# A change to a kernel

A Trainium2 kernel in raw Bass. Each change is traced through the code before it is run; then its result is given, and at the end why.

## The inputs

From the reference program:

~~~python
D_MODEL = 1024
BATCH = 1
SEQ = 512
DEPTH = 1
CHUNK = 64
N_META = 16
BLOCK = math.gcd(N_META, CHUNK)
N_MIXERS = 2
N_LAYERS_A = (DEPTH + N_MIXERS - 1) // N_MIXERS
N_LAYERS_B = DEPTH // N_MIXERS
EPS = 1e-6
D_FF = 2816
A_HEADS = 8
A_DK = D_MODEL // 2 // A_HEADS
A_DV = D_MODEL // A_HEADS
A_CONV = 4
A_QK = A_HEADS * A_DK
A_V = A_HEADS * A_DV
A_COLS = 2 * A_QK + 2 * A_V + 2 * A_HEADS
B_HEADS = 8
B_DK = 128
B_DV = D_MODEL // B_HEADS
B_F = B_HEADS * B_DK
B_I = B_HEADS * B_DV
B_COLS = 2 * B_F + 2 * B_I
MLA_HEADS = 8
Q_LORA_RANK = 256
KV_LORA_RANK = 128
QK_NOPE_DIM = 64
QK_ROPE_DIM = 32
V_HEAD_DIM = 64
MLA_SCALE = (QK_NOPE_DIM + QK_ROPE_DIM) ** -0.5
Q_BLOCK = 128
RET_HEADS = 8
RET_HEAD_DIM = 64
RET_CHUNK = 128
D_MIX = MLA_HEADS * V_HEAD_DIM + RET_HEADS * RET_HEAD_DIM
ROPE_THETA = 10000.0
D_IN = sum(IN_SIZES)
SPLIT_POINTS = tuple(int(s) for s in np.cumsum(IN_SIZES)[:-1])
_drawn_inputs = setup_inputs
def setup_inputs(seed=0):
    out = dict(first_inputs(seed))
    for name, value in second_inputs(seed + 1).items():
        if name != "x":
            out[name + "_2"] = value
    return out
def setup_inputs(seed=0):
    import zlib
    import numpy as np
    out = dict(_drawn_inputs(seed))
    spreads = {}
    factors = {'a_conv_b': 3.867,
     'ffn1_norm_2': 8.0,
     'mix_norm_2': 5.395,
     'q_norm_2': 8.0,
     'kv_norm_2': 8.0,
     'ffn2_norm_2': 23.261}
    for name, (base, spread) in spreads.items():
        noise = np.random.default_rng([zlib.crc32(name.encode()), seed]).standard_normal(out[name].shape)
        drawn = base * np.exp(spread * noise) if base else spread * noise
        out[name] = __import__('jax').numpy.asarray(drawn.astype(out[name].dtype))
    for name, factor in factors.items():
        out[name] = (out[name] * factor).astype(out[name].dtype)
    return out
~~~

## The kernel

This version passes the check below. Parts that the changes do not touch are left out, as marked.

~~~python
from contextlib import ExitStack
import numpy as np
import concourse.bass as bass
from concourse import mybir
F32 = mybir.dt.float32
F32R = mybir.dt.float32r
I32 = mybir.dt.int32
ACT = mybir.ActivationFunctionType
ALU = mybir.AluOpType
AX_X = mybir.AxisListType.X
P = 128
D = 1024
KD = D // P
META = 16
SEQ = 512
TOK = META + SEQ
HALF = TOK // 2
DFF = 2816
KF = DFF // P
EPS = 1e-6
CH = SEQ // P
HEADS = 8
# ... lines 23 to 33 left out
RET_DIM = 64
RET = HEADS * RET_DIM
ROPE_THETA = 10000.0
NCONV = 4
HID_IN_XLO = 6
NFAST = KF - NCONV
# ... lines 40 to 45 stand in the diff
VEC = {}
_n = 0
# ... lines 48 to 59 left out
def constants():
# ... lines 61 to 67 left out
    def swap(name, rows, half):
        for m in rows:
            first = (m % (2 * half)) < half
# ... lines 71 to 86 left out
def program(nc, dram, out, stop=99):
    ctx = ExitStack()
    def sb(name, shape, dt=F32):
        return ctx.enter_context(nc.sbuf_tensor(name, shape, dt))
    def region(tensors):
        with ExitStack() as r:
            return {n: r.enter_context(nc.sbuf_tensor(n, s, dt)) for n, s, dt in tensors}
# ... lines 94 to 97 left out
    def sems(stage, names):
        return {n: ctx.enter_context(nc.semaphore(f"{stage}_{n}")) for n in names}
    hT = sb("hT", [P, KD * TOK])
# ... lines 101 to 105 left out
    wa = sb("wa", [P, 2 * TOK])
    wb = sb("wb", [P, 2 * TOK])
    sq = sb("sq", [P, 2 * TOK])
    acc = sb("acc", [P, TOK])
    rbc = sb("rbc", [P, TOK])
    vec = sb("vec", [P, NVEC])
    ident = sb("ident", [P, P])
    ones = sb("ones", [P, P])
    eps = sb("eps", [P, 1])
    halfpi = sb("halfpi", [P, 1])
    cell = sb("cell", [P, 4])
    rcol = sb("rcol", [P, CH + 1])
    small = sb("small", [P, 32])
    gateb = sb("gateb", [HEADS, 2])
    with ExitStack() as r:
        ybuf = r.enter_context(nc.sbuf_tensor("ybuf", [P, KD * TOK], F32))
    xhi = sb("xhi", [P, KD * TOK], F32R)
# ... lines 123 to 127 left out
    xlo = sb("xlo", [P, KD * TOK], F32R)
# ... lines 129 to 131 left out
    sqbuf = t["sqbuf"]
    VA = A_DV + 1
    m1 = [("qkT", [P, KD * TOK], F32), ("v", [P, CH, HEADS, VA], F32), ("v_meta", [META, HEADS, VA], F32),
          ("y", [P, KD * TOK], F32), ("E", [P, HEADS * SEQ], F32), ("tri", [P, P], F32),
          ("pairs", [HEADS, HEADS // 2 * P], F32), ("cols", [P, 4 * CH * HEADS], F32), ("kw", [P, CH, P], F32),
          ("qd", [P, 2, SEQ], F32), ("C", [P, CH, VA], F32), ("fade", [P, CH], F32), ("dn", [P, 2, CH], F32),
          ("ytok", [P, 4, SEQ], F32)]
    m1r = region([(n + "_r", shape, F32R) for n, shape, _ in m1])
    m1 = region(m1)
# ... lines 141 to 156 left out
    ps = ctx.enter_context(nc.psum_tensor("ps", [P, 8, 512], F32))
    def cols(n):
        return (0, TOK) if n == TOK else (META, SEQ)
    def tile(buf, k, n, start=0):
# ... lines 161 to 166 stand in the diff
        if n == TOK:
            return [(ps[:, b + c, 0:HALF], HALF * c, HALF) for c in range(2)]
        return [(ps[:, b, :], META, SEQ)]
    def gain(name, k):
        return vec[:, VEC[name] + k:VEC[name] + k + 1]
    def kcols(w, c0, n, k0=0, kn=KD):
        return w[k0 * P:(k0 + kn) * P, c0:c0 + n].rearrange("(k p) n -> p k n", p=P)
    FFN_PIECES = [[8, 9, 10, 11, 12, 13, 14, 15], [18, 19, 20, 21, 16, 17], [0, 1, 2, 3, 4, 5, 6, 7]]
    DOWN_UNITS = [(m, q) for q in range(len(FFN_PIECES)) for m in range(2)]
    DOWN_UNITS += [(m, q) for m in range(2, KD) for q in range(len(FFN_PIECES))]
    HID_ORDER = [k for piece in FFN_PIECES for k in piece]
    NU_UP, NU_DOWN = 2 * KF, KD * len(FFN_PIECES)
    NU_FFN = NU_UP + NU_DOWN
# ... lines 180 to 197 left out
    FFNS = [
        dict(gate=f_in[0], gc=0, up=f_in[0], uc=DFF, down=f_out[0], n=TOK, norm=("norm_gains", 0), post=8),
        dict(gate=f_in[1], gc=0, up=f_in[1], uc=DFF, down=f_out[1], n=SEQ, norm=("norm_gains", 32), post=40),
        dict(gate=dram["ffn1_w_gate_2"][0], gc=0, up=dram["ffn1_w_up_2"][0], uc=0, down=dram["ffn1_w_down_2"][0],
             n=SEQ, norm=("ffn1_norm_2", 0), post=None),
        dict(gate=dram["ffn2_w_gate_2"][0], gc=0, up=dram["ffn2_w_up_2"][0], uc=0, down=dram["ffn2_w_down_2"][0],
             n=SEQ, norm=("ffn2_norm_2", 0), post=None),
    ]
    U_M1 = NU_FFN
# ... lines 207 to 218 left out
    hi_done, lo_done, unit_done = (ctx.enter_context(nc.semaphore(n)) for n in ("hi_done", "lo_done", "unit_done"))
    def slot_view(buf, u, a, n):
# ... lines 221 to 227 stand in the diff
                   hi_S4=("w_hi", 6), hi_S3=("w_hi", 7), hi_A22=("w_hi", 10), m1_kept=("kept", 1), m5_kept=("kept", 2),
                   u2_kept=("kept", 3), S1=("w_sum", 1), S2=("w_sum", 2), S4=("w_sum", 3), S3=("w_sum", 4),
# ... lines 230 to 232 left out
    norm_s, out_s = sems("norm", NORM), sems("out", OUTP)
    res_s = sems("res", ["t_ready", "h_ready"])
    ffn_s = sems("ffn", ["gate_scaled", "silu_done", "banks_free", "hid", "hid_hi", "hid_ready",
# ... lines 236 to 252 stand in the diff
                        "state_ready", "num_done", "den_ready", "scaled", "y_turned", "y_ready", "y_hi", "y_split"])
    a2 = sems("mix2", ["const", "pos", "decay", "raw_ready", "swapped", "swap_used", "roped", "angle", "trig",
# ... lines 255 to 260 left out
    fin_s = sems("fin", ["t_ready", "turned", "kept_act", "stored"])
    steps = {e: ctx.enter_context(nc.semaphore(f"{e}_step")) for e in ("dve", "act")}
# ... lines 263 to 267 left out
    def load_ffn(sp, i):
        f = FFNS[i]
        u0 = f["u0"]
# ... lines 271 to 287 left out
        for j, (m, q) in enumerate(DOWN_UNITS):
            piece = FFN_PIECES[q]
# ... lines 290 to 344 left out
    def pool_lo(pool, u0, u1):
        def lo(u, r=0):
            pool.wait_ge(hi_done, SLOTS * r + (u + 1))
            pool.tensor_tensor(wlo[:, u % SLOTS, :], raw[:, u % SLOTS, :], whi[:, u % SLOTS, :].bitcast(F32),
                               ALU.subtract).then_inc(lo_done, 1)
        whole = (u1 - u0) // SLOTS
        if whole > 0:
            with pool.Fori(0, whole) as r:
                for j in range(SLOTS):
                    lo(u0 + j, r)
        for u in range(u0 + whole * SLOTS, u1):
            lo(u)
    def pool_res(pool, i, n):
# ... lines 358 to 363 stand in the diff
        pool.tensor_tensor(dec, dec, dec_back, ALU.mult).then_inc(a2["dec_ready"], 1)
    def pool_queries(pool, m):
# ... lines 366 to 368 left out
        if m >= 2:
            pool.wait_ge(a2["out_done"], m - 1)
# ... lines 371 to 375 left out
        pool.tensor_tensor(x, x, m2["qdec"][:, 2 * m + 1:2 * m + 2, :].broadcast_to([P, CH, P]), ALU.mult) \
            .then_inc(a2["qb_ready"], 1)
# ... lines 378 to 384 stand in the diff
                .then_inc(sem, by)
# ... lines 386 to 405 left out
        return u0 + NU_UP
    def prog_gpsimd(pool):
        pool_lo(pool, 0, AHEAD)
# ... lines 409 to 419 stand in the diff
        pool_lo(pool, U_M2 + 11 + AHEAD, U_M2 + 16 + AHEAD)
# ... lines 421 to 440 left out
    def split_to(act, last):
        while cursor[0] <= min(last + AHEAD, UNITS - 1):
            split_hi(act, cursor[0])
            cursor[0] += 1
    def act_root(act, i):
        at, n = r_at[i], R_TOK.get(i, SEQ)
        c0 = 0 if n == TOK else 1
        act.wait_ge(r_s["sums"], at["sums"] + 1)
        act.activation(rcol[:, c0:], ps[:, 7, c0:CH + 1], ACT.Sqrt, scale=1.0 / D, bias=eps[:, :]) \
           .then_inc(r_s["root"], 1)
# ... lines 451 to 461 stand in the diff
            act.wait_ge(source, offset + k + 1)
            act.activation(tile(xhi, k, n), tile(hT, k, n), ACT.Copy, scale=gain(name, g0 + k)) \
               .then_inc(s["hi_ready"], 1)
            if squares:
                act.activation(tile(sqbuf, k, n), tile(hT, k, n), ACT.Square).then_inc(s["sq_ready"], 1)
    def act_ffn(act, i):
        f, s, n = FFNS[i], fast_s, FFNS[i]["n"]
        c_s, c_at, u0 = ffn_s, ffn_at[i], f["u0"]
# ... lines 470 to 474 left out
        def x_hi(names, ready, wanted):
            for name, count_ in zip(names, wanted):
                act.wait_ge(ready, count_)
                act.activation(x_operand(xop, name, 0, n), x_operand(xop_f, name, 1, n), ACT.Copy) \
                   .then_inc(c_s["x_hi"], 1)
# ... lines 480 to 591 left out
        cursor[0] = u0 + NU_UP + AHEAD + 1
    def split_to_conv(act, u0, last):
# ... lines 594 to 614 stand in the diff
            split_to(act, u0 + m)
            if m >= 1:
# ... lines 617 to 624 left out
        act.activation(gc, gc, ACT.Ln, bias=ones[0:HEADS, 0:1]).then_inc(s["softplus"], 1)
        split_to(act, u0 + 9)
        act.wait_ge(s["rows_ready"], 4)
        act.activation(gc, gc, ACT.Exp, scale=-1.0).then_inc(s["rows_exp"], 1)
# ... lines 629 to 635 left out
        def decays(h):
            act.wait_ge(s["bc_done"], h + 1)
            for c in range(CH):
                act.activation(e_tile(h)[:, c * P:(c + 1) * P], ps[:, BC_BANK[h], c * P:(c + 1) * P], ACT.Exp,
                               bias=m1["cols"][:, c * HEADS + h:c * HEADS + h + 1]).then_inc(s["E_ready"], 1)
# ... lines 641 to 668 left out
        s, u0 = a2, U_M2
# ... lines 670 to 748 left out
        act.activation(inv, inv, ACT.Exp, scale=-0.5).then_inc(a2["rroot"], 1)
# ... lines 750 to 759 left out
        s, u0 = a3, U_M2 + 20
# ... lines 761 to 815 left out
    def prog_scalar(act):
# ... lines 817 to 838 left out
        split_to(act, U_M1)
        act_root(act, N1)
        act.dma_start(m1["tri"][:, :], dram["const"][:, CONST["tri"]]).then_inc(a1["const"], 16)
# ... lines 842 to 855 stand in the diff
        act_out(act, 3, SEQ, True, FFNS[2]["u0"] + NU_UP, 3, norm=(4, "mix_norm_2"))
        act.dma_start(m2["RS"][:, 0, :].bitcast(I32), dram["positions_2"].broadcast_to([P, SEQ])) \
# ... lines 858 to 877 left out
        for c in range(CH):
            for j in range(2):
                g = 2 * c + j
                act.wait_ge(fin_s["turned"], g + 1)
                act.activation(fin["otok"][:, c, j * 512:(j + 1) * 512], ps[:, g % 4, :], ACT.Copy,
                               scale=rcol[:, c + 1:c + 2]) \
# ... lines 884 to 888 left out
    def e_tile(h, buf=None):
        return (m1["E"] if buf is None else buf)[:, h * SEQ:(h + 1) * SEQ]
    def y_part(h):
        at = h // 2 + 4 * (h % 2)
        return [m1r["qkT_r"][:, at * TOK:at * TOK + SEQ], e_tile(h, m1r["E_r"])]
# ... lines 894 to 900 left out
    def done(i, name, st):
        (r, c), (sem, at) = st, FAST_AT[name]
        step = FAST[sem]
        value = fast_at[i][sem] + step * c + at
# ... lines 905 to 908 left out
        at = (2 * (FFNS[i]["u0"] % SLOTS) + MULTS.index(name)) % (2 * SLOTS)
# ... lines 910 to 913 left out
        return dict(A11=g[:, 0:512], A12=g[:, 512:1024], A21=w[:, 0:512], A22=w[:, 512:1024])
# ... lines 915 to 924 left out
        first = x_offset("A11" if k < 4 else "A12", 1) + (k % 4) * h
        second = (x_offset("S2", 0) if k < 4 else x_offset("S4", 1)) + (k % 4) * h
        step = second - first
        return xop_f[:, first:first + 2 * step].rearrange("p (a n) -> p a n", a=2)[:, :, 0:h]
    def hid_hi_tile(k, n):
        o, w = cols(n)
        at = HID_ORDER.index(k) * TOK + o
        return xop[:, at:at + w]
    def hid_lo_tile(k, n):
        o, w = cols(n)
        if k >= HID_IN_XLO:
            return hid_r[:, k * TOK + o:k * TOK + o + w]
        at = (KF + k) * TOK + o
        return xop[:, at:at + w]
# ... lines 939 to 993 left out
    def pt_tile(u, j):
# ... lines 995 to 1000 stand in the diff
        v.wait_ge(s["root"], at["root"] + 1)
        v.reciprocal(rcol[:, c0:], rcol[:, c0:]).then_inc(s["recip"], 1)
    def r_ready(v, i):
        v.wait_ge(r_s["ready"], r_at[i]["ready"] + (2 if i in R_TOK else 1))
    def lo_of_x(v, i, k, n, name, g0):
        v.wait_ge(norm_s["hi_ready"], norm_at[i]["hi_ready"] + k + 1)
# ... lines 1007 to 1012 stand in the diff
                v.wait_ge(steps["dve"], count)
            step_count["dve"] += 1
            return v.tensor_tensor(tile(sqbuf, a, n), tile(sqbuf, a, n), tile(sqbuf, b, n), ALU.add) \
                    .then_inc(steps["dve"], 1)
        if k % 2 == 1:
            v.wait_ge(norm_s["sq_ready"], norm_at[i]["sq_ready"] + k + 1)
            add(k - 1, k)
        if k % 4 == 3:
            add(k - 3, k - 1, step_count["dve"])
        if k == KD - 1:
            v.wait_ge(steps["dve"], step_count["dve"])
            v.memset(cell[:, 0:1], 0.0).then_inc(norm_s["summed"], 1)
    def dve_norm(v, i, n, name, g0, squares=False):
# ... lines 1026 to 1029 left out
    def dve_ffn(v, i, rms, name, g0):
        f, s, n = FFNS[i], fast_s, FFNS[i]["n"]
        c_s, c_at, u0 = ffn_s, ffn_at[i], f["u0"]
# ... lines 1033 to 1049 left out
        def scaled():
            for k in range(KD):
                ins = v.scalar_tensor_tensor(out=x_halves(k, n), scalar=gain(name, g0 + k),
                                             in0=hT[:, k * TOK + o:(k + 1) * TOK].rearrange("p (a n) -> p a n", a=2),
                                             in1=(rbc[:, :] if n == TOK else ps[:, 6, :]).rearrange("p (a n) -> p a n", a=2),
                                             op0=ALU.mult, op1=ALU.mult)
                if k % 4 == 3:
                    ins.then_inc(c_s["x_ready"], 1)
        def differences():
            part = lambda name: x_operand(xop_f, name, 1, n)
# ... lines 1060 to 1102 left out
        def lo(st, name):
            v.wait_ge(*done(i, "hi_" + name, st))
            if name == "S2":
                v.wait_ge(*done(i, "S4", st))
            v.tensor_tensor(operand(wlo, i, name), ps[:, 7, :] if name == "S1" else operand(stage, i, name),
                            operand(whi, i, name).bitcast(F32), ALU.subtract).then_inc(s["w_lo_dve"], 1)
# ... lines 1109 to 1197 left out
    def free_ffn(v):
        v.memset(cell[:, 0:1], 0.0).then_inc(ffn_s["banks_free"], 2)
    def free_sums(v, n):
        v.memset(tile(sq, 1, n), 0.0).then_inc(out_s["acc_done"], 1)
        v.memset(tile(acc, 0, n), 0.0).then_inc(out_s["acc_done"], 1)
# ... lines 1203 to 1230 stand in the diff
            r_ready(v, rms)
            r0 = tile(rbc, 0, n)
        else:
            v.wait_ge(r_s["spread"], r_at[rms]["spread"] + 1)
            r0 = ps[:, 6, :]
        v.tensor_tensor(tile(wa, 0, n), tile(value, 0, n), r0, ALU.mult).then_inc(s["t_ready"], 1)
        v.wait_ge(s["t_ready"], at["t_ready"] + 1)
        v.tensor_tensor(tile(hT, 0, n), tile(hT, 0, n), tile(wa, 0, n), ALU.add).then_inc(s["h_ready"], 1)
        if n == SEQ:
            r_ready(v, rms)
        for k in range(1, KD + 2):
            if k < KD:
                if k >= 2:
                    v.wait_ge(s["h_ready"], at["h_ready"] + k - 1)
                v.tensor_tensor(tile(wa, k % 2, n), tile(value, k, n), tile(rbc, 0, n), ALU.mult).then_inc(s["t_ready"], 1)
            if k >= 2:
                lo_of_x(v, norm, k - 2, n, name, g0)
    def dve_mlstm(v):
        s, u0 = a1, U_M1
# ... lines 1250 to 1291 left out
        last = chunks(gb[:, META:TOK])[:, 0:CH - 1, P - 1:P].broadcast_to([HEADS, CH - 1, P])
# ... lines 1293 to 1379 left out
            v.tensor_tensor(out[:, :, 0:CH - 1], num[:, :, :, 0:A_DV], r.broadcast_to([P, 2, CH - 1, A_DV]), ALU.mult)              .then_inc(s["scaled"], 1)
            for i in range(2):
                v.tensor_scalar(out[:, i, CH - 1], ps[:, 5 * i, 0:A_DV], dn[:, i, CH - 1:], None, ALU.mult)                  .then_inc(s["scaled"], 1)
# ... lines 1383 to 1436 left out
        s, u0 = a2, U_M2
# ... lines 1438 to 1445 left out
        def angles(j, co, si, first=0, last=8):
# ... lines 1447 to 1598 left out
        s, u0 = a3, U_M2 + 20
# ... lines 1600 to 1683 left out
    def prog_vector(v):
# ... lines 1685 to 1687 left out
        v.tensor_copy(vec[:, 0:NGAINS], ps[:, 5, 0:NGAINS]).then_inc(init["h_ready"], 1)
# ... lines 1689 to 1693 left out
            v.tensor_copy(hv[:, k, META:TOK], ps[:, k % 4, :]).then_inc(init["h_ready"], 1)
        v.wait_ge(init["turned"], KD + 3)
        v.tensor_copy(vec[:, NGAINS:], ps[:, 5, NGAINS:NVEC]).then_inc(init["h_ready"], 1)
# ... lines 1697 to 1701 left out
        dve_out(v, 0, TOK, ybuf, NU_UP, 3, gains=(8, 0.5))
        dve_rms(v, R0)
        dve_res(v, 0, TOK, ybuf, R0, 1, "norm_gains", 16)
        for k in range(1, KD):
            sum_square(v, 1, k, TOK)
# ... lines 1707 to 1726 stand in the diff
        dve_out(v, 3, SEQ, hT, FFNS[2]["u0"] + NU_UP, 3, add=0.5, norm=(4, "mix_norm_2"))
        dve_rms(v, N4)
# ... lines 1729 to 1737 left out
        for k in range(KD):
            v.wait_ge(out_s["v_ready"], out_at[5]["v_ready"] + k + 3)
            v.tensor_scalar(fin["fin"][:, k, :], tile(hT, k, SEQ), gain("final_norm_2", k), None, ALU.mult) \
# ... lines 1741 to 1748 stand in the diff
            for o, x in zip(outs, rhs):
                ins = pe.matmul(o, lhs[l], x[r], start=first and n == 0, stop=last and n == 2)
            n += 1
        return ins
    def w_tile(u, k, n=P, c0=0, width=P):
        return [w[:, u % SLOTS, k * n + c0:k * n + c0 + width] for w in (whi, wlo)]
    def x_cols(k, o, w):
        return [x[:, k * TOK + o:k * TOK + o + w] for x in (xhi, xlo)]
    def project(pe, b, n, u, norm=None, width=P, wn=P, before_last=None):
# ... lines 1758 to 1766 left out
    def column_sums(pe, sources, n):
        chunks = ([(0, 0)] if n == TOK else []) + [(c + 1, META + c * P) for c in range(CH)]
        for c, o in chunks:
            for q, (buf, o0) in enumerate(sources):
                ins = pe.matmul(ps[:, 7, c:c + 1], buf[:, o0 + o:o0 + o + P], ones[:, 0:1], start=q == 0,
                                stop=q == len(sources) - 1, skip_group_check=True)
        ins.then_inc(r_s["sums"], 1)
    def sum_out(pe, i, n):
# ... lines 1775 to 1780 stand in the diff
    def first_tiles(pe, norm, n, banks, units):
        for k in range(KD):
            pe.wait_ge(norm_s["x_ready"], norm_at[norm]["x_ready"] + k + 1)
            for b, u in zip(banks, units):
                if k == 0:
                    pe.wait_ge(lo_done, u + 1)
# ... lines 1787 to 1790 left out
    def spread(pe, rms):
        pe.wait_ge(r_s["recip"], r_at[rms]["recip"] + 1)
        if rms in R_TOK:
            pe.transpose(ps[:, 7, 16:16 + META], rcol[0:META, 0:1].broadcast_to([META, P]), ident[0:META, 0:META])
        for c in range(CH):
            ins = pe.transpose(ps[:, 6, c * P:(c + 1) * P], rcol[:, c + 1:c + 2].broadcast_to([P, P]), ident[:, :])
        ins.then_inc(r_s["spread"], 1)
    def pe_ffn(pe, i, norm, rms, acc_of=None):
        f, s, at, n, u0 = FFNS[i], ffn_s, ffn_at[i], FFNS[i]["n"], FFNS[i]["u0"]
        def unit(r, b, g, between=None):
            u = u0 + 2 * b + g
            pe.wait_ge(lo_done, r * 4 + (u + 1))
            pe.wait_ge(s["banks_free"], at["banks_free"] + r * 2 + (b + 1))
            p = pieces((4 * g + 2 * b) if n == TOK else (2 * g + b), n)
            for k in range(KD):
                if between is not None:
                    between(k)
                ins = product(pe, [o for o, _, _ in p], w_tile(u, k), [x_cols(k, o, w) for _, o, w in p],
                              k == 0, k == KD - 1)
            ins.then_inc(unit_done, 1)
        def operand(k):
            pe.wait_ge(norm_s["x_ready"], norm_at[norm]["x_ready"] + k + 1)
        def sums(k):
            if k == (1 if n == TOK else KD - 2):
                sum_norm(pe, norm, n)
            if n == TOK and k == KD - 3:
                spread(pe, rms)
# ... lines 1818 to 1824 stand in the diff
            unit(0, 1, 0, spreading)
        else:
            pe.wait_ge(s["banks_free"], at["banks_free"] + 1)
            first_tiles(pe, norm, n, (0, 4) if n == TOK else (0, 2), (u0, u0 + 1))
# ... lines 1829 to 1835 stand in the diff
        pe_fast(pe, i)
        u0 += NU_UP
        v_at = out_at[[0, 2, 3, 5][i]]["v_ready"]
        def tile_of(m, k, u):
            p = pieces(4 * (m % 2) if n == TOK else 4 + m % 2, n)
            hids = [hid_hi_tile(k, n), hid_lo_tile(k, n)]
# ... lines 1842 to 1847 stand in the diff
                pe.wait_ge(lo_done, u0 + 2 * q + m + 1)
            for k in piece:
                pe.wait_ge(s["hid_ready"], at["hid_ready"] + HID_ORDER.index(k) + 1)
                for m in range(2):
# ... lines 1852 to 1864 stand in the diff
        def multiply(name, bank_, start):
            w = [operand(buf, i, name) for buf in (whi, wlo)]
            x = [x_operand(xop, name, low, n) for low in range(2)]
            pe.wait_ge(c_s["x_lo"], c_at["x_lo"] + MULTS.index(name) + 1)
            for k in range(4):
                for q, (l, r) in enumerate(((0, 0), (0, 1), (1, 0))):
                    ins = pe.matmul(ps[:, bank_, 0:h], w[l][:, k * P:(k + 1) * P], x[r][:, k * h:(k + 1) * h],
                                    start=start and k == 0 and q == 0, stop=k == 3 and q == 2, skip_group_check=True)
            return ins
        def m4(st):
            r, c = st
            last = r is None and c == NFAST - 1
# ... lines 1877 to 1886 left out
        def body(st):
            r, c = st
            a, b, d = acc_banks(c)
            first = r is None and c == 0
# ... lines 1891 to 1924 left out
    def pe_mlstm(pe):
        s, u0 = a1, U_M1
# ... lines 1927 to 2082 left out
        numerators(3)
        out_units(2, 4)
# ... lines 2085 to 2096 stand in the diff
            pe.wait_ge(s["raw_ready"], r + 4)
            if r >= 2:
# ... lines 2099 to 2106 left out
        for e in range(12):
# ... lines 2108 to 2110 left out
            ready = 4 if e == 0 else None
# ... lines 2112 to 2231 left out
        s, u0 = a3, U_M2 + 20
# ... lines 2233 to 2360 left out
    def prog_tensor(pe):
# ... lines 2362 to 2372 left out
        for k in range(KD):
            if k >= 4:
                pe.wait_ge(init["h_ready"], k - 2)
# ... lines 2376 to 2379 left out
        pe.transpose(ps[:, 5, 0:NVEC], vrows[:, :], ident[0:NVEC, 0:NVEC]).then_inc(init["turned"], 1)
        pe.wait_ge(init["const"], 32)
        pe_ffn(pe, 0, 0, N0)
        sum_out(pe, 0, TOK)
# ... lines 2384 to 2396 stand in the diff
        pe_ffn(pe, 3, 5, N5, 4)
        sum_out(pe, 5, SEQ)
        for c in range(CH):
            for j in range(2):
# ... lines 2401 to 2403 left out
                for k in range(4):
                    pe.wait_ge(fin_s["t_ready"], 4 * j + k + 1)
# ... lines 2406 to 2430 left out
    for name, value in inputs.items():
# ... lines 2432 to 2442 left out
~~~

## The check

Each version is built for the chip and then run in the instruction-level simulator with its race detector on. The run must end, and the outputs must be finite and agree with the reference within bounds. A version can fail by a data race, a semaphore race, a deadlock, NaN or inf, wrong values, a read of memory that it has not written, or a refusal by the build. The simulator fills memory that was never written with NaN and refuses most reads of bytes that still belong to an earlier tile.

## Change 1, to the kernel above

~~~diff
--- before.py
+++ after.py
@@ -40,6 +40,9 @@
 SLOTS = 4
 UNIT = 1024
 STARTED = 1
+SPLIT = {1: 3, 2: 1}
+LAG = 3
+HW = SEQ // 2
 AHEAD = SLOTS - 1
 VEC_ROWS = [("norm_gains", 48), ("ffn1_norm_2", 8), ("mix_norm_2", 8), ("ffn2_norm_2", 8), ("final_norm_2", 8),
             ("q_norm_2", 2), ("kv_norm_2", 1), ("a_conv_b", 8), ("a_conv_w", 32)]
@@ -161,6 +164,14 @@
         o, w = cols(n)
         ap = buf[:, bass.ds(k * TOK + o, w)]
         return ap.rearrange("p (a n) -> p a n", a=2) if n == TOK else ap
+    def half_tile(buf, k, half):
+        o = k * TOK + META + HW * half
+        return buf[:, o:o + HW]
+    def part(buf, k, n, half):
+        return tile(buf, k, n) if half is None else half_tile(buf, k, half)
+    def out_steps(i):
+        s = SPLIT.get(i, 0)
+        return [(j, None) for j in range(KD - s)] + [(j, half) for half in range(2) for j in range(KD - s, KD)][:2 * s]
     def bank(b, n, rows=P):
         return ps[0:rows, b:b + 2, 0:HALF] if n == TOK else ps[0:rows, b, :]
     def pieces(b, n):
@@ -221,7 +232,7 @@
         return buf[:, u % SLOTS, 0:a * n].rearrange("p (a n) -> p a n", a=a)
     init = sems("init", ["x0", "x1", "x2", "x3", "meta", "ident", "gains", "vecs", "const", "turned", "h_ready", "eps"])
     NORM = ["sq_ready", "summed", "hi_ready", "x_ready"]
-    OUTP = ["v_ready", "sq_ready", "acc_done"]
+    OUTP = ["v_ready", "sq_ready", "acc_done", "half_done"]
     FAST = dict(mult=7, w_hi=7, kept=3, w_sum=4, w_lo_dve=3, w_lo_pool=4, A21=1, silu=1, c22=1, gate=1)
     FAST_AT = dict(M1=("mult", 1), M5=("mult", 2), M6=("mult", 4), M2=("mult", 5), M3=("mult", 6), M7=("mult", 7),
                    M4=("mult", 10), hi_A11=("w_hi", 1), hi_S1=("w_hi", 2), hi_S2=("w_hi", 4), hi_A12=("w_hi", 5),
@@ -236,17 +247,24 @@
                          "x_ready", "x_diff", "x_hi", "x_lo"])
     fast_s = sems("fast", FAST)
     r_s = sems("rms", ["sums", "root", "recip", "spread", "ready"])
-    norm_at = [dict(sq_ready=KD * i, summed=i, hi_ready=KD * i, x_ready=KD * i) for i in range(6)]
-    out_at = [dict(v_ready=(KD + 2) * i, sq_ready=KD * i, acc_done=(KD + 2) * i) for i in range(6)]
-    res_at = [dict(t_ready=KD * i, h_ready=KD * i) for i in range(3)]
+    HALVED_NORM, HALVED_RES = (2, 3), (1, 2)
+    before_norm = [KD * (i + sum(j in HALVED_NORM for j in range(i))) for i in range(6)]
+    norm_at = [dict(sq_ready=KD * i, summed=i, hi_ready=before_norm[i], x_ready=before_norm[i]) for i in range(6)]
+    before_out = [sum(KD + SPLIT.get(j, 0) for j in range(i)) for i in range(6)]
+    out_at = [dict(v_ready=before_out[i] + 2 * i, sq_ready=before_out[i], acc_done=before_out[i] + 2 * i,
+                   half_done=before_out[i] - KD * i) for i in range(6)]
+    before_res = [KD * (i + sum(j in HALVED_RES for j in range(i))) for i in range(3)]
+    res_at = [dict(t_ready=before_res[i], h_ready=before_res[i]) for i in range(3)]
     ffn_at = [dict(gate_scaled=NCONV * i, silu_done=NCONV * i, banks_free=(NCONV + 2) * i, hid=KF * i, hid_hi=KF * i,
                    hid_ready=KF * i, x_ready=2 * i, x_diff=4 * i, x_hi=7 * i, x_lo=7 * i)
               for i in range(4)]
     fast_at = [{n: NFAST * step * i for n, step in FAST.items()} for i in range(4)]
     N0, R0, N1, R1, N2, R2, N3, N4, N5, N6 = range(10)
     R_TOK = {N0: TOK, R0: TOK, N1: TOK}
-    r_at = [dict(sums=i, root=i, recip=i, spread=i,
-                 ready=sum(2 if j in R_TOK else 1 for j in range(i))) for i in range(10)]
+    R_HALVED = (R1, R2)
+    before_r = [i + sum(j in R_HALVED for j in range(i)) for i in range(10)]
+    r_at = [dict(sums=before_r[i], root=before_r[i], recip=before_r[i], spread=before_r[i],
+                 ready=sum(2 if j in R_TOK else 0 if j in R_HALVED else 1 for j in range(i))) for i in range(10)]
     a1 = sems("mlstm", ["const", "z_ready", "conv_done", "qk_ready", "pad", "gates_read", "neg_abs", "softplus",
                         "rows_ready", "rows_exp", "v_ready", "rows_turned", "cols_ready", "bc_done", "E_ready", "E_masked",
                         "og_raw", "og_ready", "k_turned", "q_spread", "kd_ready", "qd_ready", "dots", "S_ready", "U_done",
@@ -358,6 +376,19 @@
         for k in range(1, KD):
             pool.wait_ge(res_s["t_ready"], res_at[i]["t_ready"] + k + 1)
             pool.tensor_tensor(tile(hT, k, n), tile(hT, k, n), tile(wa, k % 2, n), ALU.add).then_inc(res_s["h_ready"], 1)
+    def pool_res_half(pool, i, half, first, last):
+        at = KD * half
+        for k in range(first, last):
+            pool.wait_ge(res_s["t_ready"], res_at[i]["t_ready"] + at + k + 1)
+            h = half_tile(hT, k, half)
+            pool.tensor_tensor(h, h, half_tile(wa, k % 2, half), ALU.add).then_inc(res_s["h_ready"], 1)
+    def pool_transition(pool, i, u, u_next):
+        pool_lo(pool, u, u_next + 2)
+        pool_res_half(pool, i, 0, 1, 4)
+        pool_lo(pool, u_next + 2, u_next + 3)
+        pool_res_half(pool, i, 0, 4, KD)
+        pool_lo(pool, u_next + 3, u_next + 4)
+        pool_res_half(pool, i, 1, 1, KD)
     def pool_decays(pool):
         pool.wait_ge(a2["dec_exp"], 2 * HEADS)
         dec = m2["dec"][:, :, :]
@@ -378,7 +409,7 @@
     def pool_ffn(pool, i):
         f, s, n = FFNS[i], fast_s, FFNS[i]["n"]
         u0 = f["u0"]
-        pool_lo(pool, u0 + AHEAD, u0 + 2 * NCONV)
+        pool_lo(pool, u0 + (SLOTS if i in (1, 2) else AHEAD), u0 + 2 * NCONV)
         def lo(st, name, source, sem, by):
             pool.wait_ge(*done(i, "hi_" + name, st))
             pool.tensor_tensor(operand(wlo, i, name), source, operand(whi, i, name).bitcast(F32), ALU.subtract) \
@@ -409,11 +440,9 @@
         u = pool_ffn(pool, 0)
         pool_lo(pool, u, U_M1 + AHEAD)
         pool_res(pool, 0, TOK)
-        pool_lo(pool, U_M1 + AHEAD, FFNS[1]["u0"] + AHEAD)
-        pool_res(pool, 1, SEQ)
+        pool_transition(pool, 1, U_M1 + AHEAD, FFNS[1]["u0"])
         u = pool_ffn(pool, 1)
-        pool_lo(pool, u, FFNS[2]["u0"] + AHEAD)
-        pool_res(pool, 2, SEQ)
+        pool_transition(pool, 2, u, FFNS[2]["u0"])
         u = pool_ffn(pool, 2)
         pool_lo(pool, u, U_M2 + 11 + AHEAD)
         pool_decays(pool)
@@ -451,11 +480,14 @@
         if i == N6:
             return
         act.wait_ge(r_s["spread"], at["spread"] + 1)
-        if i in (R1, R2):
-            act.wait_ge(res_s["t_ready"], res_at[1 if i == R1 else 2]["t_ready"] + 1)
         act.activation(rbc[:, META:TOK], ps[:, 6, :], ACT.Copy).then_inc(r_s["ready"], 1)
         if n == TOK:
             act.activation(rbc[:, 0:META], ps[:, 7, 16:16 + META], ACT.Copy).then_inc(r_s["ready"], 1)
+    def act_root_half(act, i, half):
+        act.wait_ge(r_s["sums"], r_at[i]["sums"] + half + 1)
+        c = 1 + 2 * half
+        act.activation(rcol[:, c:c + 2], ps[:, 7, c:c + 2], ACT.Sqrt, scale=1.0 / D, bias=eps[:, :]) \
+           .then_inc(r_s["root"], 1)
     def act_norm(act, i, n, source, offset, squares, name, g0):
         s, at = norm_s, norm_at[i]
         for k in range(KD):
@@ -594,21 +626,56 @@
         split_to(act, min(u0 + last, u0 + 2 * NCONV - 1 - AHEAD))
     def out_done(j, per):
         return 6 if per == 3 and j < 2 else per * (j + 1)
+    def act_out_step(act, i, n, add, u0, per, norm, p):
+        s, at = out_s, out_at[i]
+        j, half = out_steps(i)[p]
+        act.wait_ge(s["acc_done"], at["acc_done"] + p + 2)
+        if add:
+            act.wait_ge(s["v_ready"], at["v_ready"] + p + 3)
+            value = tile(hT, j, n)
+        else:
+            if half == 0:
+                act.wait_ge(s["half_done"], at["half_done"] + j - KD + SPLIT[i] + 1)
+            else:
+                act.wait_ge(unit_done, STARTED + u0 + out_done(j, per))
+            value = out_bank(i, p, n, half)
+        act.activation(part(sq, j % 2, n, half), value, ACT.Square).then_inc(s["sq_ready"], 1)
+        if norm is not None:
+            act.activation(tile(xhi, j, n), value, ACT.Copy, scale=gain(norm[1], j)).then_inc(norm_s["hi_ready"], 1)
     def act_out(act, i, n, add, u0, per, norm=None):
-        s, at = out_s, out_at[i]
         split_to(act, u0 - 1)
-        for j in range(KD):
-            split_to(act, u0 + max(per * (j + 1) - 1, 5 if per == 3 else 0))
-            act.wait_ge(s["acc_done"], at["acc_done"] + j + 2)
-            if add:
-                act.wait_ge(s["v_ready"], at["v_ready"] + j + 3)
-                value = tile(hT, j, n)
-            else:
-                act.wait_ge(unit_done, STARTED + u0 + out_done(j, per))
-                value = out_bank(i, j % 4, n)
-            act.activation(tile(sq, j % 2, n), value, ACT.Square).then_inc(s["sq_ready"], 1)
-            if norm is not None:
-                act.activation(tile(xhi, j, n), value, ACT.Copy, scale=gain(norm[1], j)).then_inc(norm_s["hi_ready"], 1)
+        for p in range(KD):
+            j, half = out_steps(i)[p]
+            if half is None:
+                split_to(act, u0 + max(per * (j + 1) - 1, 5 if per == 3 else 0))
+            else:
+                split_to(act, u0 + per * (KD - SPLIT[i]))
+            act_out_step(act, i, n, add, u0, per, norm, p)
+    def act_transition(act, i, u0, per, rms, norm, name, g0):
+        s, u_next, res = norm_s, u0 + per * KD, res_at[i]["h_ready"]
+        def x_hi(k, half):
+            act.wait_ge(res_s["h_ready"], res + KD * half + k + 1)
+            act.activation(half_tile(xhi, k, half), half_tile(hT, k, half), ACT.Copy, scale=gain(name, g0 + k)) \
+               .then_inc(s["hi_ready"], 1)
+        last = KD + SPLIT[i] - 1
+        act_root_half(act, rms, 0)
+        for q in range(2):
+            if q < SPLIT[i] - 1:
+                act_out_step(act, i, SEQ, False, u0, per, None, KD + q)
+            split_to(act, u_next + 1 + q - AHEAD)
+        x_hi(0, 0)
+        x_hi(1, 0)
+        act_out_step(act, i, SEQ, False, u0, per, None, last)
+        x_hi(2, 0)
+        x_hi(3, 0)
+        act_root_half(act, rms, 1)
+        x_hi(4, 0)
+        split_to(act, u_next + 3 - AHEAD)
+        for k in range(5, KD):
+            x_hi(k, 0)
+        for k in range(KD):
+            x_hi(k, 1)
+            act.activation(tile(sqbuf, k, SEQ), tile(hT, k, SEQ), ACT.Square).then_inc(s["sq_ready"], 1)
     def act_mlstm(act):
         s, u0 = a1, U_M1
         for m in range(8):
@@ -842,14 +909,12 @@
         act.dma_start(m1["pairs"][:, :], dram["const"][0:HEADS, CONST["pairs"]]).then_inc(a1["const"], 16)
         act_mlstm(act)
         act_out(act, 1, SEQ, False, U_M1 + 25, 1)
-        act_root(act, R1)
-        act_norm(act, 2, SEQ, res_s["h_ready"], res_at[1]["h_ready"], True, "norm_gains", 32)
+        act_transition(act, 1, U_M1 + 25, 1, R1, 2, "norm_gains", 32)
         split_to(act, FFNS[1]["u0"])
         act_root(act, N2)
         act_ffn(act, 1)
         act_out(act, 2, SEQ, False, FFNS[1]["u0"] + NU_UP, 3)
-        act_root(act, R2)
-        act_norm(act, 3, SEQ, res_s["h_ready"], res_at[2]["h_ready"], True, "ffn1_norm_2", 0)
+        act_transition(act, 2, FFNS[1]["u0"] + NU_UP, 3, R2, 3, "ffn1_norm_2", 0)
         split_to(act, FFNS[2]["u0"])
         act_root(act, N3)
         act_ffn(act, 2)
@@ -995,6 +1060,7 @@
         return m3["PT"][:, u % 2, j * SEQ:(j + 1) * SEQ]
     def sums_of(g):
         return m3["sums"][:, g, :].rearrange("p (c j) -> p c j", j=QUAD)
+    SPREAD_BANK = (6, 5)
     def dve_rms(v, i):
         s, at, n = r_s, r_at[i], R_TOK.get(i, SEQ)
         c0 = 0 if n == TOK else 1
@@ -1007,6 +1073,11 @@
         v.scalar_tensor_tensor(out=tile(xlo, k, n), in0=tile(hT, k, n), scalar=gain(name, g0 + k),
                                in1=tile(xhi, k, n).bitcast(F32), op0=ALU.mult, op1=ALU.subtract) \
          .then_inc(norm_s["x_ready"], 1)
+    def pair_squares(v, i, pairs):
+        for k in range(0, 2 * pairs, 2):
+            v.wait_ge(norm_s["sq_ready"], norm_at[i]["sq_ready"] + k + 2)
+            ins = v.tensor_tensor(tile(sqbuf, k, SEQ), tile(sqbuf, k, SEQ), tile(sqbuf, k + 1, SEQ), ALU.add)
+        ins.then_inc(norm_s["summed"], 1)
     def sum_square(v, i, k, n):
         def add(a, b, *needs):
             for count in needs:
@@ -1203,28 +1274,73 @@
     def free_out(v, i, n):
         free_sums(v, n)
         v.memset(cell[:, 2:3], 0.0).then_inc(out_s["v_ready"], 2)
+    def dve_out_step(v, i, n, value, u0, per, gains, add, norm, p):
+        s, at = out_s, out_at[i]
+        j, half = out_steps(i)[p]
+        if p != KD:
+            last_half = out_steps(i)[p - 1][1] if p > 0 else None
+            if at["sq_ready"] + p > 0:
+                v.wait_ge(s["sq_ready"], at["sq_ready"] + p)
+            v.wait_ge(s["acc_done"], at["acc_done"] + p + 2)
+            a = part(acc, 0, n, last_half)
+            v.tensor_tensor(a, a, part(sq, (j + 1) % 2, n, last_half), ALU.add).then_inc(s["acc_done"], 1)
+        if add is None:
+            v.wait_ge(s["sq_ready"], at["sq_ready"] + p + 1)
+            g0, factor = gains
+            ins = v.tensor_scalar(part(value, j, n, half), out_bank(i, p, n, half), gain("norm_gains", g0 + j), factor,
+                                  ALU.mult, ALU.mult)
+            ins.then_inc(s["v_ready"], 1)
+        else:
+            v.wait_ge(unit_done, STARTED + u0 + out_done(j, per))
+            v.scalar_tensor_tensor(out=tile(value, j, n), in0=out_bank(i, j, n), scalar=add,
+                                   in1=tile(value, j, n), op0=ALU.mult, op1=ALU.add).then_inc(s["v_ready"], 1)
+        if norm is not None:
+            v.wait_ge(norm_s["hi_ready"], norm_at[norm[0]]["hi_ready"] + j + 1)
+            v.scalar_tensor_tensor(out=tile(xlo, j, n), in0=tile(value, j, n), scalar=gain(norm[1], j),
+                                   in1=tile(xhi, j, n).bitcast(F32), op0=ALU.mult, op1=ALU.subtract) \
+             .then_inc(norm_s["x_ready"], 1)
     def dve_out(v, i, n, value, u0, per, gains=None, add=None, norm=None):
-        s, at = out_s, out_at[i]
-        for j in range(KD):
-            if at["sq_ready"] + j > 0:
-                v.wait_ge(s["sq_ready"], at["sq_ready"] + j)
-            v.wait_ge(s["acc_done"], at["acc_done"] + j + 2)
-            v.tensor_tensor(tile(acc, 0, n), tile(acc, 0, n), tile(sq, (j + 1) % 2, n), ALU.add) \
-             .then_inc(s["acc_done"], 1)
-            if add is None:
-                v.wait_ge(s["sq_ready"], at["sq_ready"] + j + 1)
-                g0, factor = gains
-                v.tensor_scalar(tile(value, j, n), out_bank(i, j, n), gain("norm_gains", g0 + j), factor,
-                                ALU.mult, ALU.mult).then_inc(s["v_ready"], 1)
-            else:
-                v.wait_ge(unit_done, STARTED + u0 + out_done(j, per))
-                v.scalar_tensor_tensor(out=tile(value, j, n), in0=out_bank(i, j, n), scalar=add,
-                                       in1=tile(value, j, n), op0=ALU.mult, op1=ALU.add).then_inc(s["v_ready"], 1)
-            if norm is not None:
-                v.wait_ge(norm_s["hi_ready"], norm_at[norm[0]]["hi_ready"] + j + 1)
-                v.scalar_tensor_tensor(out=tile(xlo, j, n), in0=tile(value, j, n), scalar=gain(norm[1], j),
-                                       in1=tile(xhi, j, n).bitcast(F32), op0=ALU.mult, op1=ALU.subtract) \
-                 .then_inc(norm_s["x_ready"], 1)
+        for p in range(KD):
+            dve_out_step(v, i, n, value, u0, per, gains, add, norm, p)
+    def dve_recips(v, i, half):
+        c = 1 + 2 * half
+        v.wait_ge(r_s["root"], r_at[i]["root"] + half + 1)
+        v.reciprocal(rcol[:, c:c + 2], rcol[:, c:c + 2]).then_inc(r_s["recip"], 1)
+    def dve_transition(v, i, value, u0, per, gains, rms, norm, name, g0):
+        s, at = res_s, res_at[i]
+        def scaled(k, half):
+            if k == 0:
+                v.wait_ge(r_s["spread"], r_at[rms]["spread"] + half + 1)
+            if k >= 2:
+                v.wait_ge(s["h_ready"], at["h_ready"] + KD * half + k - 1)
+            v.tensor_tensor(half_tile(wa, k % 2, half), half_tile(value, k, half), ps[:, SPREAD_BANK[half], 0:HW], ALU.mult) \
+             .then_inc(s["t_ready"], 1)
+        def lo(k, half):
+            v.wait_ge(norm_s["hi_ready"], norm_at[norm]["hi_ready"] + KD * half + k + 1)
+            v.scalar_tensor_tensor(out=half_tile(xlo, k, half), in0=half_tile(hT, k, half), scalar=gain(name, g0 + k),
+                                   in1=half_tile(xhi, k, half).bitcast(F32), op0=ALU.mult, op1=ALU.subtract) \
+             .then_inc(norm_s["x_ready"], 1)
+        def step(p):
+            dve_out_step(v, i, SEQ, value, u0, per, gains, None, None, p)
+        first = KD + SPLIT[i] - 1
+        dve_recips(v, rms, 0)
+        for half in range(2):
+            scaled(0, half)
+            v.wait_ge(s["t_ready"], at["t_ready"] + KD * half + 1)
+            h = half_tile(hT, 0, half)
+            v.tensor_tensor(h, h, half_tile(wa, 0, half), ALU.add).then_inc(s["h_ready"], 1)
+            for k in range(1, KD + 2):
+                if k < KD:
+                    scaled(k, half)
+                if half == 0 and SPLIT[i] == 3 and k in (2, 4):
+                    step(KD + k // 2 - 1)
+                if half == 0 and k == 5:
+                    step(first)
+                if half == 0 and k == 6:
+                    dve_recips(v, rms, 1)
+                if k >= 2:
+                    lo(k - 2, half)
+        pair_squares(v, norm, 3)
     def dve_res(v, i, n, value, rms, norm, name, g0):
         s, at = res_s, res_at[i]
         if n == TOK:
@@ -1707,20 +1823,14 @@
         dve_rms(v, N1)
         dve_mlstm(v)
         dve_out(v, 1, SEQ, m1["y"], U_M1 + 25, 1, gains=(24, 1.0))
-        dve_rms(v, R1)
+        dve_transition(v, 1, m1["y"], U_M1 + 25, 1, (24, 1.0), R1, 2, "norm_gains", 32)
         free_ffn(v)
-        dve_res(v, 1, SEQ, m1["y"], R1, 2, "norm_gains", 32)
-        for k in range(1, KD):
-            sum_square(v, 2, k, SEQ)
         dve_rms(v, N2)
         dve_ffn(v, 1, N2, "norm_gains", 32)
         free_sums(v, SEQ)
         dve_out(v, 2, SEQ, ybuf, FFNS[1]["u0"] + NU_UP, 3, gains=(40, 0.5))
-        dve_rms(v, R2)
+        dve_transition(v, 2, ybuf, FFNS[1]["u0"] + NU_UP, 3, (40, 0.5), R2, 3, "ffn1_norm_2", 0)
         free_ffn(v)
-        dve_res(v, 2, SEQ, ybuf, R2, 3, "ffn1_norm_2", 0)
-        for k in range(1, KD):
-            sum_square(v, 3, k, SEQ)
         dve_rms(v, N3)
         dve_ffn(v, 2, N3, "ffn1_norm_2", 0)
         free_sums(v, SEQ)
@@ -1741,8 +1851,10 @@
              .then_inc(fin_s["t_ready"], 1)
         dve_rms(v, N6)
     NORM_OF_FFN = [0, 2, 3, 5]
-    def out_bank(i, j, n):
-        return bank(4 * (j % 2) if n == TOK else j % 2 + {1: 2, 4: 0}.get(i, 4), n)
+    def out_bank(i, p, n, half=None):
+        if half is not None:
+            return ps[:, 4 + p % 2, 0:HW]
+        return bank(4 * (p % 2) if n == TOK else p % 2 + {1: 2 if p < 2 else 4, 4: 0}.get(i, 4), n)
     def product(pe, outs, lhs, rhs, first, last):
         n = 0
         for l, r in ((0, 0), (0, 1), (1, 0)):
@@ -1775,6 +1887,57 @@
         pe.wait_ge(out_s["acc_done"], out_at[i]["acc_done"] + KD + 2)
         pe.wait_ge(out_s["sq_ready"], out_at[i]["sq_ready"] + KD)
         column_sums(pe, [(acc, 0), (sq, (KD - 1) % 2 * TOK)], n)
+    def sum_half(pe, i, half):
+        steps, c0 = KD + half * SPLIT[i], 2 * half
+        last = (KD - 1) % 2 * TOK
+        pe.wait_ge(out_s["acc_done"], out_at[i]["acc_done"] + KD + 2 + half * (SPLIT[i] - 1))
+        pe.wait_ge(out_s["sq_ready"], out_at[i]["sq_ready"] + steps)
+        for q, (buf, o) in enumerate(((acc, 0), (sq, last))):
+            for c in (c0, c0 + 1):
+                ins = pe.matmul(ps[:, 7, c + 1:c + 2], buf[:, o + META + c * P:o + META + (c + 1) * P], ones[:, 0:1],
+                                start=q == 0 and c == c0, stop=q == 1, skip_group_check=True)
+        ins.then_inc(r_s["sums"], 1)
+    def spread_half(pe, rms, half):
+        pe.wait_ge(r_s["recip"], r_at[rms]["recip"] + half + 1)
+        for c in range(2):
+            j = 2 * half + c + 1
+            ins = pe.transpose(ps[:, SPREAD_BANK[half], c * P:(c + 1) * P], rcol[:, j:j + 1].broadcast_to([P, P]), ident[:, :])
+        ins.then_inc(r_s["spread"], 1)
+    def first_halves(pe, i, rms, norm, banks, units):
+        at = norm_at[norm]["x_ready"]
+        def multiply(b, u, k, half):
+            pe.wait_ge(norm_s["x_ready"], at + KD * half + k + 1)
+            w, x = w_tile(u, k), x_cols(k, META + HW * half, HW)
+            for q, (l, r) in enumerate(((0, 0), (0, 1), (1, 0))):
+                ins = pe.matmul(ps[:, b, HW * half:HW * (half + 1)], w[l], x[r], start=half == 0 and k == 0 and q == 0,
+                                stop=k == KD - 1 and q == 2, skip_group_check=True)
+            return ins
+        for k in range(KD + LAG):
+            for b, u, lag in zip(banks, units, (0, 0, LAG)):
+                if k == lag:
+                    pe.wait_ge(lo_done, u + 1)
+                if lag <= k < KD + lag:
+                    multiply(b, u, k - lag, 0)
+            if k == 1:
+                sum_half(pe, i, 1)
+            if k == 3:
+                spread_half(pe, rms, 1)
+        for k in range(KD):
+            for b, u in zip(banks, units):
+                ins = multiply(b, u, k, 1)
+                if k == KD - 1:
+                    ins.then_inc(unit_done, 1)
+    def sum_squares(pe, i, part):
+        if part == 0:
+            pe.wait_ge(norm_s["summed"], norm_at[i]["summed"] + 1)
+        else:
+            pe.wait_ge(norm_s["sq_ready"], norm_at[i]["sq_ready"] + KD)
+        for k in ((0, 2, 4), (6, 7))[part]:
+            for c in range(CH):
+                ins = pe.matmul(ps[:, 7, c + 1:c + 2], sqbuf[:, k * TOK + META + c * P:k * TOK + META + (c + 1) * P],
+                                ones[:, 0:1], start=k == 0 and c == 0, stop=k == KD - 1, skip_group_check=True)
+        if part == 1:
+            ins.then_inc(r_s["sums"], 1)
     def sum_norm(pe, i, n):
         pe.wait_ge(norm_s["summed"], norm_at[i]["summed"] + 1)
         column_sums(pe, [(sqbuf, 0), (sqbuf, 4 * TOK)], n)
@@ -1818,7 +1981,15 @@
         def spreading(k):
             if n == SEQ and k == 1:
                 spread(pe, rms)
-        if acc_of is not None:
+        def halved(k):
+            if k in (1, 2):
+                sum_squares(pe, norm, k - 1)
+            if k == 6:
+                spread(pe, rms)
+        if norm in HALVED_NORM:
+            pe.wait_ge(s["banks_free"], at["banks_free"])
+            first_halves(pe, i, R1 if i == 1 else R2, norm, (0, 2, 1), (u0, u0 + 1, u0 + 2))
+        elif acc_of is not None:
             sum_out(pe, acc_of, n)
             unit(0, 0, 0, operand)
             unit(0, 0, 1)
@@ -1829,7 +2000,7 @@
             unit(0, 1, 0, sums)
         if n == TOK:
             pe.wait_ge(r_s["ready"], r_at[rms]["ready"] + 2)
-        unit(0, 1, 1, spreading if acc_of is None else None)
+        unit(0, 1, 1, halved if norm in HALVED_NORM else spreading if acc_of is None else None)
         for q in range(2, NCONV):
             for g in range(2):
                 unit(q // 2, q % 2, g)
@@ -1842,6 +2013,24 @@
             o0 = cols(n)[0]
             return product(pe, [o for o, _, _ in p], w_tile(u, k - min(FFN_PIECES[q])),
                            [[x[:, o - o0:o - o0 + w] for x in hids] for _, o, w in p], k == HID_ORDER[0], k == HID_ORDER[-1])
+        def half_of_tile(half):
+            pe.wait_ge(out_s["v_ready"], v_at + KD + half)
+            for q, piece in enumerate(FFN_PIECES):
+                u = u0 + NU_DOWN - len(FFN_PIECES) + q
+                if half == 0:
+                    pe.wait_ge(lo_done, u + 1)
+                for k in piece:
+                    hids = [x[:, HW * half:HW * (half + 1)] for x in (hid_hi_tile(k, n), hid_lo_tile(k, n))]
+                    ins = product(pe, [ps[:, 4 + (KD - 1 + half) % 2, 0:HW]], w_tile(u, k - min(piece)), [hids],
+                                  k == HID_ORDER[0], k == HID_ORDER[-1])
+                    if half == 1 and k == FFN_PIECES[0][2]:
+                        sum_half(pe, 2, 0)
+                    if half == 1 and k == FFN_PIECES[0][6]:
+                        spread_half(pe, R2, 0)
+                if half == 1:
+                    ins.then_inc(unit_done, 1)
+            if half == 0:
+                ins.then_inc(out_s["half_done"], 1)
         pe.wait_ge(out_s["v_ready"], v_at + 2)
         for q, piece in enumerate(FFN_PIECES):
             for m in range(2):
@@ -1852,13 +2041,17 @@
                     ins = tile_of(m, k, u0 + 2 * q + m)
                     if k == piece[-1]:
                         ins.then_inc(unit_done, 1)
-        for j in range(6, NU_DOWN):
+        whole = NU_DOWN - (len(FFN_PIECES) if i == 1 else 0)
+        for j in range(6, whole):
             m, q = DOWN_UNITS[j]
             pe.wait_ge(out_s["v_ready"], v_at + m + 1)
             pe.wait_ge(lo_done, u0 + j + 1)
             for k in FFN_PIECES[q]:
                 ins = tile_of(m, k, u0 + j)
             ins.then_inc(unit_done, 1)
+        if i == 1:
+            for half in range(2):
+                half_of_tile(half)
     def pe_fast(pe, i):
         f, s, n = FFNS[i], fast_s, FFNS[i]["n"]
         c_s, c_at, h = ffn_s, ffn_at[i], half_of(n)
@@ -2085,12 +2278,23 @@
         for h in (6, 7):
             turn(h)
         out_units(4, KD)
-        for m in range(2, KD):
-            pe.wait_ge(out_s["v_ready"], out_at[1]["v_ready"] + m + 1)
-            pe.wait_ge(lo_done, u0 + 25 + m + 1)
+        for p in range(2, KD + SPLIT[1]):
+            m, half = out_steps(1)[p]
+            pe.wait_ge(out_s["v_ready"], out_at[1]["v_ready"] + p + 1)
+            if half != 1:
+                pe.wait_ge(lo_done, u0 + 25 + m + 1)
+            at = slice(0, SEQ) if half is None else slice(HW * half, HW * (half + 1))
             for k in range(KD):
-                ins = product(pe, [ps[:, 2 + m % 2, :]], w_tile(u0 + 25 + m, k), [y_part(k)], k == 0, k == KD - 1)
-            ins.then_inc(unit_done, 1)
+                ins = product(pe, [out_bank(1, p, SEQ, half)], w_tile(u0 + 25 + m, k), [[y[:, at] for y in y_part(k)]],
+                              k == 0, k == KD - 1)
+                if p == KD and k == 2:
+                    sum_half(pe, 1, 0)
+                if p == KD and k == KD - 2:
+                    spread_half(pe, R1, 0)
+            if half == 0:
+                ins.then_inc(out_s["half_done"], 1)
+            else:
+                ins.then_inc(unit_done, 1)
     def pe_mix2(pe):
         s, u0 = a2, U_M2
         def swap(r):
@@ -2384,13 +2588,7 @@
         spread(pe, R0)
         pe.wait_ge(r_s["ready"], r_at[R0]["ready"] + 2)
         pe_mlstm(pe)
-        sum_out(pe, 1, SEQ)
-        spread(pe, R1)
-        pe.wait_ge(r_s["ready"], r_at[R1]["ready"] + 1)
         pe_ffn(pe, 1, 2, N2)
-        sum_out(pe, 2, SEQ)
-        spread(pe, R2)
-        pe.wait_ge(r_s["ready"], r_at[R2]["ready"] + 1)
         pe_ffn(pe, 2, 3, N3)
         pe_mix2(pe)
         pe_mla(pe)
~~~

### Trace

1. Hunks in order.
 - Constants: `SPLIT = {1: 3, 2: 1}`, `LAG`, `HW` = 256.
 - Helpers: `half_tile`, `part`, `out_steps`, which index `acc`, `sq`, `hT`, `wa`, `xhi`, `xlo` by half.
 - Semaphores: new `half_done`; new bases for `norm_at`, `out_at`, `res_at`, `r_at`.
 - Pool: `pool_res_half` and `pool_transition` (`hT`, `wa`, `h_ready`, `lo_done`); `pool_ffn` starts one unit later for FFNs 1 and 2.
 - ACT: `act_root_half`, `act_out_step`, `act_transition` (`rcol`, bank 7, `sq`, `xhi`, `sqbuf`).
 - DVE: `dve_out_step`, `dve_recips`, `dve_transition`, `pair_squares`, `SPREAD_BANK = (6, 5)`.
 - PE: `out_bank` by step, `sum_half`, `spread_half`, `first_halves`, `sum_squares`, `half_of_tile`, a new output loop in `pe_mlstm`; whole sums and spreads R1/R2 removed.

2. Step lists. `out_steps(1)` is (0..4, None), then (5,0), (6,0), (7,0), (5,1), (6,1), (7,1): 11 steps, p = 0..10. `out_steps(2)` is (0..6, None), (7,0), (7,1): 9 steps. With no split the slice `[:0]` leaves 8. Lengths equal KD + SPLIT, as `before_out` assumes.

3. Banks of output 1. Steps 0 and 1 use banks 2 and 3; steps 2..4 use 4, 5, 4; half steps `4 + p % 2` give 5, 4, 5, 4, 5, 4. Could step 2 overwrite something the mixer still holds in bank 4? PE waits for `v_ready` base + 3, which is step 0 finished on DVE after its mixer work, and that step waits for ACT's square of step 0. Both readers have left the mixer by then. The alternation of banks with the wait `p + 1` means step p-2 is finished before step p writes its bank.

4. `first_halves` banks (0, 2, 1) against `unit`: u0 is 2g+b = 0, u0+1 is 2, u0+2 is 1. These match, and u0+3 goes to bank 3. The `banks_free` wait is only the previous total, but the first multiply also waits for `x_ready`, produced after output steps 0..7. Bank 2 was last read in step 0. No conflict appears.

5. Spread of half 1 into bank 5: step 9 of output 1 also lives there. `spread_half(…, 1)` waits for the second `recip`, which DVE issues at k = 6 after `step(first)`; DVE's step 9 itself waits for ACT's `sq_ready`. Bank 5 would be free by then, provided those steps run.

6. Squares by half. Step 5 has `last_half` None and adds the whole of `sq[0]` (tile 4). Steps 6 and 7 add tiles 5 and 6 for half 0. Step 8, (5,1), must add nothing, because tile 4 is already in both halves; `if p != KD:` skips it. Steps 9 and 10 add tiles 5 and 6 for half 1. The data flow is right; the counts remain to be checked.

7. Count `acc_done` in output 1, relative to its base `at`. `free_sums` gives +2. Every executed add gives +1: `v.tensor_tensor(a, a, part(sq, …), ALU.add).then_inc(s["acc_done"], 1)`. Step 0 waits for at+2 and leaves at+3; a middle trip, step 4, waits for at+6 and leaves at+7; step 7 waits for at+9 and leaves at+10. The base itself is 8 + 2 = 10, which matches output 0's two frees and eight adds.

8. Step 8. ACT waits `at["acc_done"] + p + 2` = at+10, met. DVE skips the block, so there is no wait and no increment: the semaphore stays at at+10. DVE then waits for `sq_ready` at+9, scales, and raises `v_ready`.

9. Step 9. ACT reaches it in `act_transition` with q = 1 (`q < SPLIT[i] - 1`, 1 < 2): `act.wait_ge(s["acc_done"], at["acc_done"] + p + 2)` is at+11. The value is at+10. DVE reaches it at k = 4 by `step(KD + k // 2 - 1)` = step(9) and waits for the same at+11 before the add that would supply it. Can another instruction raise it? The printed incrementers are `free_sums` and this add; both run on DVE. The next `free_sums(v, SEQ)` stands after `dve_transition` and `dve_ffn(v, 1, …)`, behind the blocked wait.

10. Might the undisplayed lines supply one more? They are unchanged, and the old bases `(KD + 2) * i` gave exactly two plus eight per output. `out_at[1]` is still 10, so an extra earlier count would have made the old waits loose, not exact. Nothing printed points to one, and `free_sums` is shown entire.

11. Cross-check with `sum_half`: it waits for `KD + 2 + half * (SPLIT[i] - 1)`, which is at+12 for half 1. That is the count with step 8 skipped. So `sum_half` agrees with the skip, while the waits in `act_out_step` and `dve_out_step` assume one increment per step. The base of output 2 has the same error: `before_out[2] + 4` = 19 + 4 = 23, while a completed output 1 would end at 10 + 12 = 22.

12. Can the others proceed? ACT blocks at q = 1, before `x_hi(0, 0)`. DVE gets no farther than k = 2: `lo(0, 0)` waits for `hi_ready`, which ACT has not raised. So DVE does not even reach k = 4; this corrects step 9's picture of DVE, and ACT's wait alone already needs DVE's step 9 add. PE waits for `v_ready` or for `x_ready`; Pool's residual of k = 2 and later needs DVE's `scaled`, which stops too. Either way the cycle is closed: ACT needs at+11, only DVE can give it, and DVE needs ACT.

13. Is the order otherwise a problem even before this? `xhi` shares bytes with `ybuf`, but output 1 writes `m1["y"]`; for output 2 `x_hi(k, 0)` follows `h_ready`, itself after DVE's read of that half. `h_ready` is raised by DVE for k = 0 and by Pool from k = 1, and Pool waits for a later `t_ready`. No earlier race is visible up to the block.

14. Operands. The half matmuls are 256 columns in one bank, the transposes write 128 columns in fp32, Pool touches only SBUF, and DVE's `scaled` reads one PSUM input. Nothing here suggests a refusal.

15. Weighing: the shortage of one `acc_done` in output 1 occurs on every schedule, before any half-1 output is finished. ACT stops at the wait for at+11 and DVE can never issue the add behind it. The forecast is a run that does not end.

Verdict before the run: it deadlocks (chance of passing: 4 in 100).

### Result

The version deadlocked.

~~~text
DeadlockException: Deadlock detected!
simulate(): machine quiescent with 27 timeline(s) still parked — deadlock:
  core 0 I-10314: parked on SemWait { wait: SyncWait { sync_type: semaphore, id: 122, ant_name: Some("norm_x_ready"), wait_mode: sem_ge_imm, wait_value: Some(17), wait_reg: None }, receive_overhead_ns: 29 }
  core 0 I-2140: parked on SemWait { wait: SyncWait { sync_type: semaphore, id: 125, ant_name: Some("out_acc_done"), wait_mode: sem_ge_imm, wait_value: Some(21), wait_reg: None }, receive_overhead_ns: 4 }
  core 0 I-286: parked on SemWait { wait: SyncWait { sync_type: semaphore, id: 105, ant_name: Some("lo_done"), wait_mode: sem_ge_imm, wait_value: Some(104), wait_reg: None }, receive_overhead_ns: 0 }
  core 0 I-4797: parked on SemWait { wait: SyncWait { sync_type: semaphore, id: 121, ant_name: Some("norm_hi_ready"), wait_mode: sem_ge_imm, wait_value: Some(17), wait_reg: None }, receive_overhead_ns: 7 }
[cut]
~~~

## Trying a fix

Step 9 found it: the parked out_acc_done wait for 21 is output 1's base 10 + 11. The later waits must count one add fewer after the skipped step 8, and, as step 11 noted, so must each later base. sum_half already does.

~~~diff
--- before.py
+++ after.py
@@ -252,5 +252,6 @@
     norm_at = [dict(sq_ready=KD * i, summed=i, hi_ready=before_norm[i], x_ready=before_norm[i]) for i in range(6)]
     before_out = [sum(KD + SPLIT.get(j, 0) for j in range(i)) for i in range(6)]
-    out_at = [dict(v_ready=before_out[i] + 2 * i, sq_ready=before_out[i], acc_done=before_out[i] + 2 * i,
+    out_at = [dict(v_ready=before_out[i] + 2 * i, sq_ready=before_out[i],
+                   acc_done=before_out[i] + 2 * i - sum(j in SPLIT for j in range(i)),
                    half_done=before_out[i] - KD * i) for i in range(6)]
     before_res = [KD * (i + sum(j in HALVED_RES for j in range(i))) for i in range(3)]
@@ -630,5 +631,5 @@
         s, at = out_s, out_at[i]
         j, half = out_steps(i)[p]
-        act.wait_ge(s["acc_done"], at["acc_done"] + p + 2)
+        act.wait_ge(s["acc_done"], at["acc_done"] + p + 2 - (1 if p > KD else 0))
         if add:
             act.wait_ge(s["v_ready"], at["v_ready"] + p + 3)
@@ -1282,5 +1283,5 @@
             if at["sq_ready"] + p > 0:
                 v.wait_ge(s["sq_ready"], at["sq_ready"] + p)
-            v.wait_ge(s["acc_done"], at["acc_done"] + p + 2)
+            v.wait_ge(s["acc_done"], at["acc_done"] + p + 2 - (1 if p > KD else 0))
             a = part(acc, 0, n, last_half)
             v.tensor_tensor(a, a, part(sq, (j + 1) % 2, n, last_half), ALU.add).then_inc(s["acc_done"], 1)
~~~

Steps 9 and 10 of output 1 then wait for 20 and 21, which the adds of steps 7 and 9 supply. At step 10 that still keeps tile 5's square until it is added. Output 1 ends at 22 and output 2 at 32, the new bases. The remaining risk is a fault hidden behind the block, chiefly an overlap of xlo or xhi with memory placed in left-out lines. The counts traced past the block close, so a pass is likelier. Chance of passing: 77 in 100.

The patched version passed the check.

The run confirms that the patched counts close: the version ends with right values, though it was not run on a chip. The patch cures the fault and gives up no overlap. No run tested the base hunk alone, but the count asks for it: with the old base of 23, output 2's first step would wait for 25, and its two frees bring the semaphore only from 22 to 24. Another place was step 8: an `acc_done` increment there would keep the steps' waits and the bases, but `sum_half` for half 1 of output 1 would have to wait for one more.

## Why change 1 failed

A wait for at least a count needs increments that add up to that count. That rule comes from the code: each later wait and each later stage's base has to follow the adds that are really issued. Before the change every output step made exactly one add, so two frees and eight steps always filled the `KD + 2` that the bases assumed. A chip's semaphore would never reach the missing count, so it would hang too.

The trace in hindsight. Steps 7 to 9 decided it. Step 12 settled DVE's position: its stop at k = 2 matches the message's `norm_hi_ready` wait for 17.

Step 9 has DVE reach the step 9 add at k = 4 and wait there, which is false and which step 12 itself corrects. Step 12 has a false statement of its own: "Pool's residual of k = 2 and later needs DVE's `scaled`, which stops too". `scaled(2, 0)` is issued before `lo(0, 0)` in the same trip, so the third `t_ready` is raised; only k = 3 and later lack theirs. Step 15's "before any half-1 output is finished" is false too: step 8, (5,1), is squared and scaled and raises `v_ready`, as the trace's own step 8 says, and the block comes one step later.

Step 12 left PE at "`v_ready` or for `x_ready`"; the message gives 17 on `norm_x_ready`. The wrong base of output 2 in step 11 lay behind the first block, so the failing run could not show it; the patched version corrects it as well. Step 10 leaned on left-out lines, and the message's 21 agrees with its base of 10.

To carry over. When a step loop gains a trip that skips an increment, recount that semaphore trip by trip against every later wait on it, and against the base carried to the next stage.
